# A change to a kernel

A Trainium2 kernel in raw Bass. Each change is traced through the code before it is run; then its result is given, and at the end why.

## The inputs

From the reference program:

~~~python
D_MODEL = 1024
BATCH = 1
SEQ = 512
DEPTH = 1
MIX_WIDTH = D_MODEL
CONV_WIDTH = D_MODEL // 2
CONV_GROUPS = 8
CONV_GROUP_DIM = CONV_WIDTH // CONV_GROUPS
CONV_KSIZE = 31
GMLP_WIDTH = MIX_WIDTH - CONV_WIDTH
GMLP_HEADS = 8
GMLP_HEAD_DIM = GMLP_WIDTH // GMLP_HEADS
CHUNK = 128
N_GROUPS = 4
EXPERTS_PER_GROUP = 8
N_EXPERTS = N_GROUPS * EXPERTS_PER_GROUP
TOP_K_INNER = 2
D_EXPERT = D_MODEL // 4
N_MOD = 6
EPS = 1e-6
kernel_name = "hybrid_conv_gmlp_hmoe_block"
_drawn_inputs = setup_inputs
def setup_inputs(seed: int = 0) -> dict:
    key = jax.random.key(seed)
    ks = jax.random.split(key, 24)
    f32 = jnp.float32
    L, D = DEPTH, D_MODEL
    n = lambda k, shape, s: jax.random.normal(k, shape, f32) * s
    return {
        "x": n(ks[0], (BATCH, SEQ, D), 1.0),
        "c": n(ks[1], (BATCH, D), 1.0),
        "w_ada": n(ks[2], (L, D, N_MOD * D), 0.5 * D ** -0.5),
        "b_ada": n(ks[3], (L, N_MOD * D), 0.01),
        "g_mix": 1.0 + n(ks[4], (L, D), 0.02),
        "w_in": n(ks[5], (L, D, 2 * MIX_WIDTH), D ** -0.5),
        "conv_w": n(ks[6], (L, CONV_KSIZE, CONV_WIDTH), CONV_KSIZE ** -0.5),
        "conv_b": n(ks[7], (L, CONV_WIDTH), 0.01),
        "conv_ln_g": 1.0 + n(ks[8], (L, CONV_GROUPS, CONV_GROUP_DIM), 0.02),
        "conv_ln_b": n(ks[9], (L, CONV_GROUPS, CONV_GROUP_DIM), 0.01),
        "sgu_ln_g": 1.0 + n(ks[10], (L, GMLP_HEADS, GMLP_HEAD_DIM), 0.02),
        "sgu_ln_b": n(ks[11], (L, GMLP_HEADS, GMLP_HEAD_DIM), 0.01),
        "sgu_w": n(ks[12], (L, GMLP_HEADS, CHUNK, CHUNK), CHUNK ** -0.5),
        "sgu_b": 1.0 + n(ks[13], (L, GMLP_HEADS, CHUNK), 0.1),
        "w_out": n(ks[14], (L, MIX_WIDTH, D), MIX_WIDTH ** -0.5),
        "g_ffn": 1.0 + n(ks[15], (L, D), 0.02),
        "w_coarse": n(ks[16], (L, D, N_GROUPS), D ** -0.5),
        "b_coarse": n(ks[17], (L, N_GROUPS), 0.01),
        "w_fine": n(ks[18], (L, N_GROUPS, D, EXPERTS_PER_GROUP), D ** -0.5),
        "b_fine": n(ks[19], (L, N_GROUPS, EXPERTS_PER_GROUP), 0.01),
        "w_gate": n(ks[20], (L, N_EXPERTS, D, D_EXPERT), D ** -0.5),
        "w_up": n(ks[21], (L, N_EXPERTS, D, D_EXPERT), D ** -0.5),
        "w_down": n(ks[22], (L, N_EXPERTS, D_EXPERT, D), D_EXPERT ** -0.5),
        "g_final": 1.0 + n(ks[23], (D,), 0.02),
    }
def setup_inputs(seed=0):
    import zlib
    import numpy as np
    out = dict(_drawn_inputs(seed))
    spreads = {}
    factors = {'b_ada': 4.465,
     'g_mix': 7.957,
     'conv_b': 8.0,
     'conv_ln_g': 8.0,
     'conv_ln_b': 64.0,
     'sgu_ln_g': 8.0,
     'sgu_ln_b': 8.0,
     'sgu_b': 3.194,
     'g_ffn': 5.961,
     'b_coarse': 8.0,
     'b_fine': 8.0,
     'g_final': 8.541}
    for name, (base, spread) in spreads.items():
        noise = np.random.default_rng([zlib.crc32(name.encode()), seed]).standard_normal(out[name].shape)
        drawn = base * np.exp(spread * noise) if base else spread * noise
        out[name] = __import__('jax').numpy.asarray(drawn.astype(out[name].dtype))
    for name, factor in factors.items():
        out[name] = (out[name] * factor).astype(out[name].dtype)
    return out
~~~

## The kernel

This version passes the check below. Parts that the changes do not touch are left out, as marked.

~~~python
from contextlib import ExitStack, contextmanager
import concourse.bass as bass
from concourse import mybir
P = 128
F32 = mybir.dt.float32
F16 = mybir.dt.float16
I32 = mybir.dt.int32
U32 = mybir.dt.uint32
ALU = mybir.AluOpType
ACT = mybir.ActivationFunctionType
AX_X = mybir.AxisListType.X
def build_block(nc, x, c, w_ada, b_ada, g_mix, w_in, conv_w, conv_b, conv_ln_g, conv_ln_b,
                sgu_ln_g, sgu_ln_b, sgu_w, sgu_b, w_out, g_ffn, w_coarse, b_coarse,
                w_fine, b_fine, w_gate, w_up, w_down, g_final, out):
    S, D = x.shape[1], x.shape[2]
    KC = D // P
    T = S // P
    CW = conv_w.shape[2]
    CT = CW // P
# ... lines 20 to 23 left out
    G = w_coarse.shape[2]
    EG = w_fine.shape[3]
    NE = G * EG
    DE = w_gate.shape[3]
    FC = DE // P
    NV = TAPS + 5 + 2
    HALF = D // 2
    SLOTS = 64
    NR = G + NE
    EPS = 1e-6
    RING = 6
    N_CONST = 6
    SLOT_W = 2 * KC * DE + FC * D
# ... lines 37 to 41 left out
    OOB = 2 * S * 2
    XG = 3
    assert (S, D, CW, HD, NE, DE, OOB) == (512, 1024, 512, 64, 32, 256, 2048)
    xn_rows = nc.dram_tensor("xn_rows", [S, D], F32).ap()
    y_rows = nc.dram_tensor("y_rows", [2 * 2 * S, HALF], F32).ap()
    with ExitStack() as ctx:
        def sb(name, shape, dt=F32):
            return ctx.enter_context(nc.sbuf_tensor(name, shape, dt))
        def sem(name):
            return ctx.enter_context(nc.semaphore(name))
        ps = ctx.enter_context(nc.psum_tensor("ps", [P, 8, HALF], F32))
        ring = sb("ring", [P, RING * SLOT_W])
        work = sb("work", [P, 12288])
        x_sb = sb("x_sb", [P, T, D])
        mod2 = sb("mod2", [P, HALF])
        ident = sb("ident", [P, P])
# ... lines 58 to 61 left out
        ones16 = sb("ones16", [P, P], F16)
# ... lines 63 to 74 left out
        tok_id = sb("tok_id", [P, T])
        stat = sb("stat", [P, 8, T])
        def ring_at(off, n):
            return ring[:, off:off + n]
# ... lines 79 to 81 left out
        bada_sb = ring_at(o, ROUNDS * HALF).rearrange("p (r n) -> p r n", r=ROUNDS)
        c_rep = ring_at(o + ROUNDS * HALF, KC * 32).rearrange("p (k m) -> p k m", k=KC)
        o = 2 * SLOT_W
        win_u = ring_at(o, KC * CW).rearrange("p (k n) -> p k n", k=KC)
        win_v = ring_at(o + 4096, KC * CW).rearrange("p (k n) -> p k n", k=KC)
        h_t = ring_at(o + 8192, KC * S).rearrange("p (k n) -> p k n", k=KC)
        o = 4 * SLOT_W
        win_a = ring_at(o, KC * CW).rearrange("p (k n) -> p k n", k=KC)
        win_g = ring_at(o + 4096, KC * CW).rearrange("p (k n) -> p k n", k=KC)
        y_pad = ring_at(o + 8192, CT * (S + PAD)).rearrange("p (i n) -> p i n", i=CT)
        v_sb = ring_at(o, T * CW).rearrange("p (t n) -> p t n", t=T)
        v_t = ring_at(o + 2048, CT * S).rearrange("p (i n) -> p i n", i=CT)
        w_sgu_t = ring_at(o + 4096, HEADS * P).rearrange("p (h n) -> p h n", h=HEADS)
        ln_sq = ring_at(o + 5120, S)
# ... lines 96 to 102 stand in the diff
        xn = work[:, 0:4096].rearrange("p (t n) -> p t n", t=T)
        sig = work[:, 4096:5120].rearrange("p (b n) -> p b n", b=2)
        w_sgu_raw = work[:, 5120:6144].rearrange("p (h n) -> p h n", h=HEADS)
        conv_raw = work[0:NV, 6144:6656]
        fine_raw = work[:, 6656:6912].rearrange("p (g k e) -> p g k e", g=G, k=KC)
        coarse_raw = work[:, 6912:6944].rearrange("p (k g) -> p k g", k=KC)
        tri = work[:, 6944:7072]
        mod01 = work[:, 0:2 * HALF].rearrange("p (r n) -> p r n", r=2)
        xg = work[:, 0:XG * D].rearrange("p (b k n) -> p b k n", b=XG, k=KC)
        xt = work[:, 3072:4096].rearrange("p (b k n) -> p b k n", b=2, k=KC)
# ... lines 113 to 116 left out
        picks = work[:, 5888:6400].bitcast(F16).rearrange("p (b t n) -> p b t n", b=2, t=T)
        o = [6400]
        def rt(n, dt=F32):
            a = work[:, o[0]:o[0] + n]
            o[0] += n
            return a if dt == F32 else a.bitcast(dt)
        coarse8 = rt(T * 8).rearrange("p (t n) -> p t n", t=T)
        top_c = rt(T * 8).rearrange("p (t n) -> p t n", t=T)
        top_ci = rt(T * 8, U32).rearrange("p (t n) -> p t n", t=T)
        c_exp = rt(T * 8).rearrange("p (t n) -> p t n", t=T)
        neg_max = rt(T)
        p_grp = rt(T)
        grp = rt(T)
        grp_hot = rt(T * G).rearrange("p (t g) -> p t g", t=T)
        fine_m = rt(T * NE).rearrange("p (t g e) -> p t g e", t=T, g=G)
        fine_s = rt(T * EG).rearrange("p (t e) -> p t e", t=T)
        top_f = rt(T * 8).rearrange("p (t n) -> p t n", t=T)
        top_fi = rt(T * 8, U32).rearrange("p (t n) -> p t n", t=T)
        gate_k = rt(2 * T).rearrange("p (k t) -> p k t", k=2)
        expert_k = rt(2 * T).rearrange("p (k t) -> p k t", k=2)
        e_diff = rt(T)
        hot0 = rt(T * NE).rearrange("p (t e) -> p t e", t=T)
# ... lines 139 to 145 stand in the diff
        block_info = rt(2 * NE, I32).rearrange("p (v e) -> p v e", v=2)
        row_idx_x = rt(2, U32)
        xg_x = rt(D).rearrange("p (k n) -> p k n", k=KC)
        xt_x = rt(KC * SLOTS).rearrange("p (k n) -> p k n", k=KC)
        gate_act_x, hid_x, hid_t_x = rt(P), rt(P), rt(P)
        y_exp_x = rt(HALF)
        picks_x = rt(T * P // 2, F16).rearrange("p (t n) -> p t n", t=T)
        assert o[0] <= 12288
        y_back = ring_at(0, T * 2 * D).rearrange("p (t k h n) -> p t k h n", t=T, k=2, h=2)
        acc = ring_at(T * 2 * D, 2 * D).rearrange("p (b n) -> p b n", b=2)
        gt2b = ring_at(T * 2 * D + 2 * D, D)
        gfin = ring_at(T * 2 * D + 3 * D, D)
        sq_junk = ring_at(T * 2 * D + 4 * D, D)
# ... lines 159 to 168 left out
        expert_in = [sem(f"expert_in{r}") for r in range(RING)]
        pool_consts = sem("pool_consts")
        pool_order = sem("pool_order")
# ... lines 172 to 174 left out
        dve_order = sem("dve_order")
# ... lines 176 to 211 left out
        conv_out = sem("conv_out")
        sgu_mixed = sem("sgu_mixed")
        sgu_out = sem("sgu_out")
        mix_done = sem("mix_done")
        x2_ready = sem("x2_ready")
# ... lines 217 to 223 stand in the diff
        h2_act = sem("h2_act")
        logits_done = sem("logits_done")
        logits_ready = sem("logits_ready")
        neg_max_ready = sem("neg_max_ready")
        c_exp_ready = sem("c_exp_ready")
        diff_ready = sem("diff_ready")
# ... lines 230 to 235 stand in the diff
        rows_ready = sem("rows_ready")
        gathered = [sem(f"gathered{b}") for b in range(XG)]
        xg_turned = sem("xg_turned")
        xt_ready = sem("xt_ready")
# ... lines 240 to 282 left out
        gate_dram = w_gate.rearrange("l e (p k) f -> (l e) p (k f)", k=KC)
        up_dram = w_up.rearrange("l e (p k) f -> (l e) p (k f)", k=KC)
# ... lines 285 to 301 stand in the diff
            blocks = eng.value_load(block_info[0:1, 0, bass.ds(e, 1)], min_val=0, max_val=S // SLOTS)
            with eng.If(blocks > 1):
                before = eng.value_load(block_info[0:1, 1, bass.ds(e, 1)], min_val=0, max_val=2 * S // SLOTS)
                with eng.Fori(1, blocks) as j:
                    yield before + j - 1
        @block.sync
        def _(sp):
            for t in range(T):
                sp.dma_start(x_sb[:, t, :], x_rows[t]).then_inc(x_in[t], 16)
            def ada_unit(n):
                b = n % ADA_BUFS
                if n >= ADA_BUFS:
                    sp.wait_ge(ada_used, n - ADA_BUFS + 1)
                r, k = n // KC, n % KC
                sp.dma_start(ada_buf(b), ada_v[:, k, r * ROUND:(r + 1) * ROUND]).then_inc(ada_in[b], 16)
            for n in range(KC):
                ada_unit(n)
            for q, dst, first in ((0, win_a, 0), (1, win_g, CW), (3, win_v, 3 * CW), (2, win_u, 2 * CW)):
                sp.dma_start(dst, win_dram[:, :, first:first + CW]).then_inc(win_in[q], 16)
            for n in range(KC, ROUNDS * KC):
                ada_unit(n)
            sp.wait_ge(z_done, 2 * CT)
            for h in range(HEADS):
                rows = slice(HD * (h % 2), HD * (h % 2) + HD)
                sp.dma_start(sgu_b_row[rows, h // 2, :], sgu_b[0, h:h + 1, :].to_broadcast([HD, P])
                             ).then_inc(sgu_rows_in, 16)
            sp.wait_ge(glu_ready, CT)
            sp.wait_ge(sgu_w_ready, 2)
            sp.wait_ge(router_packed, 1)
            sp.wait_ge(gt1_spread, 2)
            sp.wait_ge(mod_cols_in[0], 32)
            sp.dma_start(wout_sb, wout_dram).then_inc(wout_in, 16)
            sp.wait_ge(ada_used, ROUNDS * KC)
            sp.wait_ge(mod_rows_ready, ROUNDS)
            load_expert(sp, 0, 0, expert_in[0])
            load_expert(sp, 1, 1, expert_in[1])
            sp.wait_ge(z_done, 2 * CT + CT + T)
            load_expert(sp, 2, 2, expert_in[2])
            load_expert(sp, 3, 3, expert_in[3])
# ... lines 341 to 351 stand in the diff
                    sp.wait_ge(down_done, RING * i + r + 1)
                    load_expert(sp, e, r, expert_in[r])
            for e in range(NE - NE % RING, NE):
                sp.wait_ge(down_done, e - RING + 1)
                load_expert(sp, e, e % RING, expert_in[e % RING])
            sp.wait_ge(all_scattered, 1)
            back = y_rows.rearrange("(h k t p) n -> t k p h n", h=2, k=2, p=P)
            for t in range(T):
                for k in range(2):
                    sp.dma_start(y_back[:, t, k], back[t, k]).then_inc(y_in[t], 16)
            for t in range(T):
                sp.wait_ge(out_ready, t + 1)
                sp.dma_start(out_rows[t], x_sb[:, t, :]).then_inc(out_stored, 16)
            sp.wait_ge(out_stored, 16 * T)
        @block.gpsimd
        def _(pool):
            done = [0]
            def link(ins):
                ins.then_inc(pool_order, 1)
                done[0] += 1
                pool.wait_ge(pool_order, done[0])
            link(pool.memset(eps_col[:], EPS))
            link(pool.memset(ident[:], 1.0))
            pool.affine_select(out=ident[:], in_=ident[:], compare_op=ALU.is_equal, fill=0.0, base=0,
                               pattern=[[1, P]], channel_multiplier=-1).then_inc(norm_ready, 1)
            pool.memset(bada_sb, 0.0).then_inc(bada_zero, 1)
            pool.wait_ge(bada_zero, 1)
            bada_v = b_ada.rearrange("l (r q n) -> l r q n", q=4, n=HALF)
# ... lines 380 to 386 left out
            link(pool.affine_select(out=tri, in_=tri, compare_op=ALU.is_ge, fill=0.0, base=0,
                                    pattern=[[1, P]], channel_multiplier=-1))
            link(pool.memset(ones16[:], 1.0))
            link(pool.affine_select(out=before16[:], in_=ones16[:], compare_op=ALU.is_gt, fill=0.0, base=0,
                                    pattern=[[1, P]], channel_multiplier=-1))
            slot_i = slot_iota[:].bitcast(I32)
# ... lines 393 to 399 stand in the diff
            pool.memset(y_pad[:, :, 0:PAD], 0.0).then_inc(pool_consts, 1)
            pool.wait_ge(consts_in, 16 * N_CONST)
            link(pool.tensor_copy(w_router[:, :, 0:G], coarse_raw))
            for g in range(G):
                copied = pool.tensor_copy(w_router[:, :, G + g * EG:G + (g + 1) * EG], fine_raw[:, g])
# ... lines 405 to 410 stand in the diff
                    pool.wait_ge(xg_turned, e - XG + 1)
                pool.sem_inc(pool_go, 1)
                pool.indirect_dma_start(
                    xg[0:SLOTS, b3].rearrange("p k n -> p (k n)"), None, xn_rows,
                    bass.IndirectOffsetOnAxis(row_idx[0:SLOTS, b6, 0:1], 0),
                    bounds_check=S - 1, oob_is_err=False).then_inc(gathered[b3], 16)
            def scatter(e, b2, b6):
                pool.wait_ge(y_ready, e + 1)
                pool.sem_inc(pool_go, 1)
# ... lines 420 to 429 stand in the diff
                    pool.sem_inc(pool_go, 1)
                    pool.indirect_dma_start(
                        xg_x[0:SLOTS].rearrange("p k n -> p (k n)"), None, xn_rows,
                        bass.IndirectOffsetOnAxis(row_idx_x[0:SLOTS, 0:1], 0),
                        bounds_check=S - 1, oob_is_err=False).then_inc(ov_gathered, 16)
                    pool.wait_ge(ov_y, n + 1)
                    pool.sem_inc(pool_go, 1)
                    pool.indirect_dma_start(
                        y_rows, bass.IndirectOffsetOnAxis(row_idx_x[:, 1:2], 0), y_exp_x, None,
                        bounds_check=4 * S - 1, oob_is_err=False).then_inc(ov_scattered, 16)
# ... lines 440 to 457 left out
            for b in range(2):
                pool.wait_ge(scattered[b], 16 * NE // 2)
            pool.sem_inc(all_scattered, 1)
        @block.scalar
        def _(act):
            done = [0]
            def link(ins):
                ins.then_inc(act_order, 1)
                done[0] += 1
                act.wait_ge(act_order, done[0])
# ... lines 468 to 473 left out
            ):
                act.dma_start(conv_raw[row:row + src.shape[0]], src).then_inc(rows_in, 16)
# ... lines 476 to 487 left out
            for t in range(T):
                act.wait_ge(x_in[t], 16)
                link(act.activation(xn[:, t, :], x_sb[:, t, :], ACT.Square, accum_out=stat[:, 0, t:t + 1]))
                act.activation(stat[:, 1, t:t + 1], stat[:, 0, t:t + 1], ACT.Sqrt, bias=eps_col[:],
                               scale=1.0 / D).then_inc(x_root, 1)
# ... lines 493 to 511 left out
            def ln_square(n):
# ... lines 513 to 515 left out
                act.activation(ln_sq, ln_yc[:, n % 2, :], ACT.Square).then_inc(ln_squared, 1)
# ... lines 517 to 529 left out
            for n in range(2 * CT, 4 * CT):
# ... lines 531 to 541 left out
                if 9 <= n < 11:
                    act.wait_ge(gt1_spread, n - 8)
                    act.copy(gt1b[:, (n - 9) * HALF:(n - 8) * HALF], ps[:, 7, :]).then_inc(gt1_ready, 1)
# ... lines 545 to 550 left out
                if n + 1 < 8:
                    ln_square(n + 1)
            for i in range(CT):
# ... lines 554 to 577 stand in the diff
                               accum_out=p_grp[:, t:t + 1]).then_inc(c_exp_ready, 1)
            act.wait_ge(diff_ready, 1)
            act.activation(e_diff, e_diff, ACT.Exp).then_inc(diff_exp, 1)
            def turn_out(dst, bank, used, at, got):
                act.wait_ge(used, at)
                for k in range(KC):
                    last = act.activation(dst[:, k, :], ps[:, bank, k * SLOTS:(k + 1) * SLOTS], ACT.Identity,
                                          bias=mod_col[:, 0, k:k + 1], scale=a2_col[:, k:k + 1])
                last.then_inc(got, 1)
            def silu(dst, bank, used, at, got):
                act.wait_ge(used, at)
                act.activation(dst, ps[:, bank, 0:P], ACT.Silu).then_inc(got, 1)
            def y_out(dst, bank, used, at, got):
                act.wait_ge(used, at)
                act.copy(dst, ps[:, bank, :]).then_inc(got, 1)
            def expert_step(e, b2, first, last):
                if not last:
                    if not first:
                        act.wait_ge(gate_up_done, e)
                    turn_out(xt[:, 1 - b2], 1 - b2, xg_turned, e + 2, xt_ready)
# ... lines 598 to 600 left out
                if not first:
                    y_out(y_exp[:, 1 - b2, :], 6 - b2, down_done, e, y_ready)
                with extra_blocks(act, e) as n:
# ... lines 604 to 611 stand in the diff
            with act.Fori(0, 4) as i:
                for r in range(RING):
                    e = 3 + RING * i + r
                    act.wait_ge(scattered[r % 2], 16 * (3 * i + r // 2 + 1))
                    expert_step(e, (1 + r) % 2, False, False)
            for e in range(3 + 4 * RING, NE + 1):
                act.wait_ge(scattered[(e - 3) % 2], 16 * ((e - 3) // 2 + 1))
                if e < NE:
                    expert_step(e, e % 2, False, e == NE - 1)
                else:
                    y_out(y_exp[:, 1, :], 6, down_done, NE, y_ready)
            act.wait_ge(down_done, NE)
            act.dma_start(gfin, g_final.rearrange("(o d) -> o d", o=1).to_broadcast([P, D])
# ... lines 625 to 627 left out
            act.copy(gt2b[:, HALF:D], ps[:, 1, :]).then_inc(gt2_ready, 1)
            for t in range(T):
# ... lines 630 to 632 left out
                act.activation(acc[:, t % 2, :], y_back[:, t, 0].rearrange("p h n -> p (h n)"), ACT.Copy,
                               scale=gate_k[:, 0, t:t + 1]).then_inc(y0_scaled, 1)
                act.wait_ge(x3_ready, t + 1)
                link(act.activation(sq_junk, x_sb[:, t, :], ACT.Square, accum_out=stat[:, 4, t:t + 1]))
                act.activation(stat[:, 5, t:t + 1], stat[:, 4, t:t + 1], ACT.Sqrt, bias=eps_col[:],
                               scale=1.0 / D).then_inc(x3_root, 1)
        @block.vector
        def _(dve):
            done = [0]
            def link(ins):
                ins.then_inc(dve_order, 1)
                done[0] += 1
                dve.wait_ge(dve_order, done[0])
            dve.wait_ge(c_act_ready, 1)
            dve.tensor_copy(c_rep, c_col[:].unsqueeze(2).to_broadcast([P, KC, 32])).then_inc(c_rep_ready, 1)
# ... lines 648 to 655 left out
            def mod_rows(r, rows, bank):
                dve.wait_ge(ada_used, KC * (r + 1))
                dve.tensor_tensor(rows, ps[:, bank, :], bada_sb[:, r, :], ALU.add).then_inc(mod_rows_ready, 1)
# ... lines 659 to 669 left out
            dve.scalar_tensor_tensor(a1_col[:].rearrange("p (h j) -> p h j", h=2),
                                     mod1_nat[:, 1, :].rearrange("p (h j) -> p h j", h=2), 1.0,
                                     conv_c[:, :, TAPS + 5:TAPS + 7].rearrange("p j h -> p h j"),
                                     ALU.add, ALU.mult).then_inc(a1_ready, 1)
            dve.wait_ge(a1_ready, 1)
            dve.wait_ge(xnt_ready_dve, KC // 2)
            for k in range(0, KC, 2):
                dve.tensor_scalar(h_t[:, k, :], h_t[:, k, :], a1_col[:, k:k + 1], mod1_nat[:, 0, k:k + 1],
                                  ALU.mult, ALU.add).then_inc(h_dve, 1)
# ... lines 679 to 699 left out
            def ln_centre(n):
                src = v_t[:, n, :] if n < CT else y_cat[:, n - CT, :]
                dve.wait_ge(ln_mean, n + 1)
                dve.tensor_tensor(ln_yc[:, n % 2, :], src, ps[:, 5, :], ALU.subtract).then_inc(ln_centred, 1)
            def ln_norm(n):
                dst = v_t[:, n, :] if n < CT else y_cat[:, n - CT, :]
                dve.wait_ge(ln_rooted, n + 1)
                dve.reciprocal(ln_root, ln_root).then_inc(ln_rstd, 1)
                dve.wait_ge(ln_rstd, n + 1)
                dve.tensor_tensor(dst, ln_yc[:, n % 2, :], ln_root, ALU.mult).then_inc(ln_normed, 1)
            def sgu_weights(j):
                dve.wait_ge(sgu_w_turned, j + 1)
                dve.tensor_tensor(w_sgu_t[:, 4 * j:4 * j + 4, :],
                                  ps[:, 7, :].rearrange("p (h n) -> p h n", h=4),
                                  tri.unsqueeze(1).to_broadcast([P, 4, P]), ALU.mult).then_inc(sgu_w_ready, 1)
# ... lines 715 to 740 left out
            for i in range(CT):
                dve.wait_ge(sgu_mixed, 1)
                dve.wait_ge(sgu_rows_in, 16 * HEADS)
                bank = ps[:, i, :].rearrange("p (c n) -> p c n", c=T)
# ... lines 745 to 753 left out
            dve.scalar_tensor_tensor(a2_col[:], mod_col[:, 1, :], 1.0, gffn_col[:], ALU.add, ALU.mult
                                     ).then_inc(a2_ready, 1)
            dve.wait_ge(gt1_ready, 2)
            def residual(t):
                for h in range(2):
                    bank = 2 * (t % 2) + h
                    cols = slice(h * HALF, (h + 1) * HALF)
                    dve.wait_ge(mix_done, 2 * t + h + 1)
                    link(dve.tensor_tensor(ps[:, bank, :], ps[:, bank, :], gt1b[:, cols], ALU.mult))
                    dve.tensor_tensor(x_sb[:, t, cols], x_sb[:, t, cols], ps[:, bank, :], ALU.add
                                      ).then_inc(x2_ready, 1)
# ... lines 765 to 771 stand in the diff
                dve.wait_ge(a2_ready, 1)
                for k in range(KC // 2):
                    dve.tensor_scalar(y_cat[:, k, t * P:(t + 1) * P], ps[:, 4 + k // 4, (k % 4) * P:(k % 4 + 1) * P],
                                      a2_col[:, k:k + 1], mod_col[:, 0, k:k + 1], ALU.mult, ALU.add
                                      ).then_inc(h2_dve, 1)
            def logits_out(t):
                dve.wait_ge(logits_done, t + 1)
                dve.tensor_tensor(logits[:, t, :], ps[:, 6 + t % 2, 0:NR], b_router[:], ALU.add
# ... lines 780 to 789 stand in the diff
            for t in range(T):
                last = dve.max(top_c[:, t, :], coarse8[:, t, :])
            link(last)
            dve.tensor_scalar(neg_max, top_c[:, :, 0], -1.0, None, ALU.mult).then_inc(neg_max_ready, 1)
# ... lines 794 to 802 stand in the diff
            link(last)
            link(dve.reduce_sum(fine_s, fine_m.rearrange("p t g e -> p t e g"), AX_X))
# ... lines 805 to 807 left out
            dve.tensor_tensor(e_diff, top_f[:, :, 1], top_f[:, :, 0], ALU.subtract).then_inc(diff_ready, 1)
            for t in range(T):
# ... lines 810 to 856 stand in the diff
                                  ALU.is_equal).then_inc(got, 1)
            def rows(dst, used, at, got):
                dve.wait_ge(used, at)
                dve.tensor_scalar(dst, ps[:, 7, 0:2], row_off[:], None, ALU.add).then_inc(got, 1)
            def hidden(dst, act_in, bank, used, at, got):
                dve.wait_ge(used, at)
                dve.tensor_tensor(dst, act_in, ps[:, bank, P:2 * P], ALU.mult).then_inc(got, 1)
# ... lines 864 to 866 left out
            def step(e, b2, b6, first, pick_next, rows_next):
# ... lines 868 to 878 left out
                with extra_blocks(dve, e) as n:
                    past = place[:, :, bass.ds(e, 1)]
                    dve.tensor_scalar(past, past, -float(SLOTS), None, ALU.add).then_inc(ov_place, 1)
                    dve.wait_ge(ov_place, n + 1)
                    pick(e, picks_x, ov_picks)
                    dve.wait_ge(ov_free, n + 1)
# ... lines 885 to 897 stand in the diff
                for r in range(RING):
                    dve.wait_ge(scattered[r % 2], 16 * (3 * i + r // 2 + 1))
                    step(3 + RING * i + r, (3 + r) % 2, (3 + r + AHEAD) % RING, False, True, True)
            for e in range(3 + 4 * RING, NE):
                if e + AHEAD < NE:
                    dve.wait_ge(scattered[(e - 3) % 2], 16 * ((e - 3) // 2 + 1))
                step(e, e % 2, (e + AHEAD) % RING, False, e + AHEAD + 1 < NE, e + AHEAD < NE)
            dve.wait_ge(gt2_ready, 1)
            dve.wait_ge(gfin_in, 16)
            for t in range(T):
                a = acc[:, t % 2, :]
                dve.wait_ge(y0_scaled, t + 1)
                link(dve.scalar_tensor_tensor(a, y_back[:, t, 1].rearrange("p h n -> p (h n)"),
                                              gate_k[:, 1, t:t + 1], a, ALU.mult, ALU.add))
                link(dve.tensor_tensor(a, a, gt2b, ALU.mult))
                dve.tensor_tensor(x_sb[:, t, :], x_sb[:, t, :], a, ALU.add).then_inc(x3_ready, 1)
                dve.wait_ge(x3_root, t + 1)
                link(dve.reciprocal(stat[:, 6, t:t + 1], stat[:, 5, t:t + 1]))
                dve.scalar_tensor_tensor(x_sb[:, t, :], x_sb[:, t, :], stat[:, 6, t:t + 1], gfin,
                                         ALU.mult, ALU.mult).then_inc(out_ready, 1)
        @block.tensor
        def _(pe):
# ... lines 920 to 948 left out
            def z_tile(n):
                bank = n % 4
# ... lines 951 to 1031 left out
            for ch in range(T):
                for h in range(HEADS):
                    last = pe.matmul(ps[HD * (h % 2):HD * (h % 2) + HD, h // 2, ch * P:(ch + 1) * P],
                                     v_sb[:, ch, h * HD:(h + 1) * HD], w_sgu_t[:, h, :], start=True, stop=True,
                                     skip_group_check=True)
            last.then_inc(sgu_mixed, 1)
            ln_mean_of(2 * CT - 2)
# ... lines 1039 to 1064 stand in the diff
                pe.wait_ge(h2_dve, KC // 2 * (t + 1))
                for k in range(KC):
                    last = pe.matmul(ps[:, 6 + t % 2, 0:NR], y_cat[:, k, t * P:(t + 1) * P],
                                     w_router[:, k, :], start=(k == 0), stop=(k == KC - 1), skip_group_check=True)
                last.then_inc(logits_done, 1)
# ... lines 1070 to 1089 stand in the diff
                                     row_vals[:, t, bass.ds(e, 1), :].rearrange("p o v -> p (o v)"),
                                     start=(t == 0), stop=(t == T - 1), skip_group_check=True)
                last.then_inc(got, 1)
            def turn(src, bank, got):
                pe.sem_inc(tokens_here, 1)
                for k in range(KC):
                    last = pe.transpose(ps[:, bank, k * SLOTS:(k + 1) * SLOTS], src[0:SLOTS, k, :],
                                        ident[0:SLOTS, 0:SLOTS])
                last.then_inc(got, 1)
            def gate_up(src, bank, slot, got):
                w = ring[:, slot * SLOT_W:slot * SLOT_W + GU_W].rearrange("p (g k f) -> p g k f", g=2, k=KC)
                for k in range(KC):
                    for j in range(2):
                        last = pe.matmul(ps[SLOTS * j:SLOTS * (j + 1), bank, 0:2 * P].rearrange(
# ... lines 1104 to 1106 left out
            def turn_hidden(src, got):
                pe.transpose(ps[:, 4, 0:P], src, ident[:]).then_inc(got, 1)
            def down(src, bank, slot, got):
                w = ring[:, slot * SLOT_W + GU_W:(slot + 1) * SLOT_W].rearrange("p (c n) -> p c n", c=FC)
                for f in range(FC):
                    for j in range(2):
                        last = pe.matmul(ps[SLOTS * j:SLOTS * (j + 1), bank, :], src[:, f * SLOTS:(f + 1) * SLOTS],
                                         w[:, f, j * HALF:(j + 1) * HALF], start=(f == 0), stop=(f == FC - 1),
                                         skip_group_check=True)
                last.then_inc(got, 1)
            def step(e, b2, slot, b3, tokens, weights, first, y_free, find, nxt):
# ... lines 1118 to 1121 left out
                if nxt:
                    if not first:
                        pe.wait_ge(xt_ready, e)
                    pe.wait_ge(gathered[b3], tokens)
                    turn(xg[:, b3], 1 - b2, xg_turned)
                pe.wait_ge(xt_ready, e + 1)
                if not first:
                    pe.wait_ge(hid_ready, e)
                pe.wait_ge(expert_in[slot], weights)
# ... lines 1131 to 1138 left out
                with extra_blocks(pe, e) as n:
# ... lines 1140 to 1147 left out
                    turn(xg_x, b2, ov_turned)
                    pe.wait_ge(ov_xt, n + 1)
                    gate_up(xt_x, 3 - b2, slot, ov_gate_up)
                    pe.wait_ge(ov_hid, n + 1)
                    turn_hidden(hid_x, ov_hid_turned)
                    pe.wait_ge(ov_hid_t, n + 1)
# ... lines 1154 to 1160 stand in the diff
                    pe.wait_ge(rows_ready, e)
# ... lines 1162 to 1167 stand in the diff
                for r in range(RING):
                    s = (3 + r) % RING
                    step(3 + RING * i + r, (1 + r) % 2, s, (4 + r) % XG, 16 * (2 * i + (4 + r) // XG + 1),
                         48 * (i + (3 + r) // RING + 1), False, True, True, True)
            for e in range(3 + 4 * RING, NE):
                step(e, e % 2, e % RING, (e + 1) % XG, 16 * ((e + 1) // XG + 1), 48 * (e // RING + 1),
                     False, True, e + AHEAD < NE, e + 1 < NE)
            pe.wait_ge(y_ready, NE - 2)
            pe.wait_ge(hid_t_ready, NE)
            down(hid_t[:, (NE - 1) % 2], 6, (NE - 1) % RING, down_done)
# ... lines 1178 to 1200 left out
~~~

## The check

Each version is built for the chip and then run in the instruction-level simulator with its race detector on. The run must end, and the outputs must be finite and agree with the reference within bounds. A version can fail by a data race, a semaphore race, a deadlock, NaN or inf, wrong values, a read of memory that it has not written, or a refusal by the build. The simulator fills memory that was never written with NaN and refuses most reads of bytes that still belong to an earlier tile.

## Change 1, to the kernel above

~~~diff
--- before.py
+++ after.py
@@ -96,7 +96,7 @@
         sgu_b_row = ring_at(o + 6144, CT * P).rearrange("p (i n) -> p i n", i=CT)
         ln_yc = ring_at(o + 6656, 2 * S).rearrange("p (b n) -> p b n", b=2)
         ln_root = ring_at(o + 7680, S)
-        xn2 = ring_at(o + 10240, D).rearrange("p (k n) -> p k n", k=KC)
+        xn2 = ring_at(o + 8192, 2 * D).rearrange("p (b k n) -> p b k n", b=2, k=KC)
         gt1b = ring_at(o + 11264, D)
         wout_sb = work[:, 0:8192].rearrange("p (m n) -> p m n", m=KC)
         y_cat = work[:, 8192:12288].rearrange("p (m n) -> p m n", m=KC)
@@ -139,7 +139,6 @@
         hot1 = rt(T * NE).rearrange("p (t e) -> p t e", t=T)
         place = rt(T * NE).rearrange("p (t e) -> p t e", t=T)
         hot16 = rt(T * NE // 2, F16).rearrange("p (t e) -> p t e", t=T)
-        pre16 = rt((T + 1) * NE // 2, F16).rearrange("p (t e) -> p t e", t=T + 1)
         row_vals = rt(T * NE, F16).rearrange("p (t e v) -> p t e v", t=T, v=2)
         row_idx = rt(2 * RING, U32).rearrange("p (b v) -> p b v", v=2)
         blocks_f = rt(2 * NE).rearrange("p (v e) -> p v e", v=2)
@@ -217,7 +216,7 @@
         x2_squared = sem("x2_squared")
         x2_root = sem("x2_root")
         xn2_ready = sem("xn2_ready")
-        xn2_stored = sem("xn2_stored")
+        xn2_stored = [sem(f"xn2_stored{b}") for b in range(2)]
         xn2_turned = sem("xn2_turned")
         a2_ready = sem("a2_ready")
         h2_dve = sem("h2_dve")
@@ -230,6 +229,8 @@
         diff_exp = sem("diff_exp")
         hot_ready = sem("hot_ready")
         counted = sem("counted")
+        rows_from = sem("rows_from")
+        places_ready = sem("places_ready")
         routed = sem("routed")
         picks_ready = sem("picks_ready")
         rows_found = sem("rows_found")
@@ -285,17 +286,12 @@
         down_dram = w_down.rearrange("l e (c p) n -> (l e) p c n", p=P)
         def col_of(v):
             return v.rearrange("l (p k) -> (l p) k", k=KC)
-        def load_gate_up(eng, e, slot, done):
+        def load_expert(eng, e, slot, done):
             base = ring[:, slot * SLOT_W:(slot + 1) * SLOT_W]
             eng.dma_start(base[:, 0:GU_W // 2], gate_dram[e]).then_inc(done, 16)
             eng.dma_start(base[:, GU_W // 2:GU_W], up_dram[e]).then_inc(done, 16)
-        def load_down(eng, e, slot, done):
-            base = ring[:, slot * SLOT_W:(slot + 1) * SLOT_W]
             eng.dma_start(base[:, GU_W:SLOT_W].rearrange("p (c n) -> p c n", c=FC),
                           down_dram[e]).then_inc(done, 16)
-        def load_expert(eng, e, slot, done):
-            load_gate_up(eng, e, slot, done)
-            load_down(eng, e, slot, done)
         block = ctx.enter_context(nc.Block())
         @contextmanager
         def extra_blocks(eng, e):
@@ -341,11 +337,11 @@
             sp.wait_ge(conv_out, CT)
             sp.wait_ge(sgu_out, CT)
             load_expert(sp, 4, 4, expert_in[4])
-            load_gate_up(sp, 5, 5, expert_in[5])
             sp.wait_ge(xn2_turned, T)
-            sp.wait_ge(xn2_stored, 16 * T)
+            for b in range(2):
+                sp.wait_ge(xn2_stored[b], 16 * T // 2)
             sp.wait_ge(x2_ready, 2 * T)
-            load_down(sp, 5, 5, expert_in[5])
+            load_expert(sp, 5, 5, expert_in[5])
             with sp.Fori(0, (NE - RING) // RING) as i:
                 for r in range(RING):
                     e = RING + RING * i + r
@@ -393,7 +389,7 @@
             link(pool.iota(slot_i, pattern=[[0, 2], [1, SLOTS]], base=0, channel_multiplier=0))
             link(pool.tensor_copy(slot_iota[:], slot_i))
             tok_i = tok_id[:].bitcast(I32)
-            link(pool.iota(tok_i, pattern=[[P, T]], base=0, channel_multiplier=1))
+            link(pool.iota(tok_i, pattern=[[P, T]], base=-OOB, channel_multiplier=1))
             link(pool.tensor_copy(tok_id[:], tok_i))
             link(pool.memset(row_off[0:SLOTS, :], float(OOB)))
             link(pool.memset(row_off[SLOTS:P, :], float(OOB + 2 * S)))
@@ -405,6 +401,11 @@
                 if g < G - 1:
                     link(copied)
             copied.then_inc(router_packed, 1)
+            pool.wait_ge(mix_done, 2 * T)
+            pool.tensor_copy(row_vals[:, :, :, 0], tok_id[:].unsqueeze(2).to_broadcast([P, T, NE])
+                             ).then_inc(rows_from, 1)
+            link(pool.memset(xg, 0.0))
+            link(pool.memset(xg_x, 0.0))
             def gather(e, b3, b6, wait_buffer):
                 pool.wait_ge(rows_ready, e + 1)
                 if wait_buffer:
@@ -420,10 +421,12 @@
                 pool.indirect_dma_start(
                     y_rows, bass.IndirectOffsetOnAxis(row_idx[:, b6, 1:2], 0), y_exp[:, b2], None,
                     bounds_check=4 * S - 1, oob_is_err=False).then_inc(scattered[b2], 16)
-            pool.wait_ge(xn2_stored, 16 * T)
+            for b in range(2):
+                pool.wait_ge(xn2_stored[b], 16 * T // 2)
             for e in range(AHEAD + 1):
                 gather(e, e % XG, e % RING, e >= XG)
             pool.sem_inc(ov_free, 1)
+            pool.wait_ge(routed, 1)
             def extra(e):
                 with extra_blocks(pool, e) as n:
                     pool.wait_ge(ov_rows, n + 1)
@@ -554,24 +557,29 @@
                 act.wait_ge(ln_normed, CT + i + 1)
                 act.activation(y_cat[:, i, :], y_cat[:, i, :], ACT.Silu, bias=conv_c[:, i, TAPS + 2:TAPS + 3],
                                scale=conv_c[:, i, TAPS + 1:TAPS + 2]).then_inc(conv_out, 1)
-            for t in range(T):
+            def norm2(t):
+                row = xn2[:, t % 2].rearrange("p k n -> p (k n)")
                 act.wait_ge(x2_ready, 2 * t + 2)
-                if t >= 1:
-                    act.wait_ge(xn2_stored, 16 * t)
-                    act.wait_ge(xn2_turned, t)
-                link(act.activation(xn2.rearrange("p k n -> p (k n)"), x_sb[:, t, :], ACT.Square,
-                                    accum_out=stat[:, 2, t:t + 1]))
+                if t >= 2:
+                    act.wait_ge(xn2_stored[t % 2], 16)
+                    act.wait_ge(xn2_turned, t - 1)
+                link(act.activation(row, x_sb[:, t, :], ACT.Square, accum_out=stat[:, 2, t:t + 1]))
                 act.activation(stat[:, 3, t:t + 1], stat[:, 2, t:t + 1], ACT.Sqrt, bias=eps_col[:],
                                scale=1.0 / D).then_inc(x2_root, 1)
                 act.wait_ge(xn2_ready, t + 1)
-                act.dma_start(xn_rows[t * P:(t + 1) * P, :], xn2.rearrange("p k n -> p (k n)")
-                              ).then_inc(xn2_stored, 16)
+                act.dma_start(xn_rows[t * P:(t + 1) * P, :], row).then_inc(xn2_stored[t % 2], 16)
+            def h2_out(t):
                 act.wait_ge(xn2_turned, t + 1)
                 act.wait_ge(a2_ready, 1)
                 for k in range(KC // 2, KC):
                     act.activation(y_cat[:, k, t * P:(t + 1) * P], ps[:, 4 + k // 4, (k % 4) * P:(k % 4 + 1) * P],
                                    ACT.Identity, bias=mod_col[:, 0, k:k + 1], scale=a2_col[:, k:k + 1]
                                    ).then_inc(h2_act, 1)
+            norm2(0)
+            for t in range(T):
+                if t + 1 < T:
+                    norm2(t + 1)
+                h2_out(t)
             act.wait_ge(neg_max_ready, 1)
             for t in range(T):
                 act.activation(c_exp[:, t, 0:G], logits[:, t, 0:G], ACT.Exp, bias=neg_max[:, t:t + 1],
@@ -604,8 +612,8 @@
                     turn_out(xt_x, b2, ov_turned, n + 1, ov_xt)
                     silu(gate_act_x, 3 - b2, ov_gate_up, n + 1, ov_silu)
                     y_out(y_exp_x, 5 + b2, ov_down, n + 1, ov_y)
+            turn_out(xt[:, 0], 0, xg_turned, 1, xt_ready)
             act.wait_ge(routed, 1)
-            turn_out(xt[:, 0], 0, xg_turned, 1, xt_ready)
             expert_step(0, 0, True, False)
             for e in (1, 2):
                 expert_step(e, e % 2, False, False)
@@ -765,7 +773,7 @@
                 dve.wait_ge(x2_root, t + 1)
                 dve.wait_ge(x2_ready, 2 * t + 2)
                 link(dve.reciprocal(stat[:, 7, t:t + 1], stat[:, 3, t:t + 1]))
-                dve.tensor_scalar(xn2, x_sb[:, t, :].rearrange("p (n k) -> p k n", k=KC),
+                dve.tensor_scalar(xn2[:, t % 2], x_sb[:, t, :].rearrange("p (n k) -> p k n", k=KC),
                                   stat[:, 7, t:t + 1], None, ALU.mult).then_inc(xn2_ready, 1)
             def router_in(t):
                 dve.wait_ge(xn2_turned, t + 1)
@@ -780,10 +788,12 @@
                                   ).then_inc(logits_ready, 1)
             residual(0)
             for t in range(T):
-                router_in(t)
                 if t + 1 < T:
                     residual(t + 1)
-                logits_out(t)
+                if t >= 1:
+                    logits_out(t - 1)
+                router_in(t)
+            logits_out(T - 1)
             dve.wait_ge(logits_ready, T)
             link(dve.memset(coarse8, -3.0e38))
             link(dve.tensor_copy(coarse8[:, :, 0:G], logits[:, :, 0:G]))
@@ -794,9 +804,8 @@
             for t in range(T):
                 last = dve.max_index(top_ci[:, t, :], top_c[:, t, :], coarse8[:, t, :])
             link(last)
-            link(dve.tensor_copy(grp, top_ci[:, :, 0]))
             small = slot_iota[:, 0:G].unsqueeze(1).to_broadcast([P, T, G])
-            link(dve.tensor_tensor(grp_hot, small, grp.unsqueeze(2).to_broadcast([P, T, G]), ALU.is_equal))
+            link(dve.tensor_tensor(grp_hot, small, top_ci[:, :, 0:1].to_broadcast([P, T, G]), ALU.is_equal))
             for t in range(T):
                 last = dve.tensor_tensor(fine_m[:, t], logits[:, t, G:NR].rearrange("p (g e) -> p g e", g=G),
                                          grp_hot[:, t, :].unsqueeze(2).to_broadcast([P, G, EG]), ALU.mult)
@@ -810,47 +819,25 @@
                 last = dve.max_index(top_fi[:, t, :], top_f[:, t, :], fine_s[:, t, :])
             link(last)
             for k in range(2):
-                link(dve.tensor_copy(expert_k[:, k, :], top_fi[:, :, k]))
-                link(dve.scalar_tensor_tensor(expert_k[:, k, :], grp, float(EG), expert_k[:, k, :],
-                                              ALU.mult, ALU.add))
+                last = dve.scalar_tensor_tensor(expert_k[:, k, :], top_ci[:, :, 0], float(EG), top_fi[:, :, k],
+                                                ALU.mult, ALU.add)
+            link(last)
             wide = slot_iota[:, 0:NE].unsqueeze(1).to_broadcast([P, T, NE])
             for k, hot in enumerate((hot0, hot1)):
-                link(dve.tensor_tensor(hot, wide, expert_k[:, k, :].unsqueeze(2).to_broadcast([P, T, NE]),
-                                       ALU.is_equal))
-            link(dve.tensor_tensor(hot0, hot0, hot1, ALU.add))
-            link(dve.tensor_copy(hot16, hot0))
-            link(dve.memset(pre16[:, 0, :], 0.0))
-            for t in range(T):
-                last = dve.tensor_tensor(pre16[:, t + 1, :], pre16[:, t, :], hot16[:, t, :], ALU.add)
-                if t < T - 1:
-                    link(last)
-            last.then_inc(hot_ready, 1)
-            link(dve.tensor_scalar(stat[:, 0, :], tok_id[:], -float(OOB), None, ALU.add))
-            tok_b = stat[:, 0, :].unsqueeze(2).to_broadcast([P, T, NE])
-            link(dve.tensor_copy(row_vals[:, :, :, 0], tok_b))
-            link(dve.tensor_scalar(hot1, hot1, float(S), None, ALU.mult))
-            link(dve.tensor_tensor(row_vals[:, :, :, 1], hot1, tok_b, ALU.add))
+                last = dve.tensor_tensor(hot, wide, expert_k[:, k, :].unsqueeze(2).to_broadcast([P, T, NE]),
+                                         ALU.is_equal)
+            link(last)
+            dve.tensor_tensor(hot16, hot0, hot1, ALU.add).then_inc(hot_ready, 1)
+            dve.wait_ge(rows_from, 1)
+            dve.scalar_tensor_tensor(row_vals[:, :, :, 1], hot1, float(S), row_vals[:, :, :, 0], ALU.mult, ALU.add
+                                     ).then_inc(dve_order, 1)
+            done[0] += 1
             dve.wait_ge(counted, 1)
-            link(dve.scalar_tensor_tensor(place, ps[:, 7, 0:T * NE].rearrange("p (t e) -> p t e", t=T), 1.0, hot0,
+            dve.wait_ge(hot_ready, 1)
+            link(dve.scalar_tensor_tensor(place, ps[:, 7, 0:T * NE].rearrange("p (t e) -> p t e", t=T), 1.0, hot16,
                                           ALU.add, ALU.mult))
             link(dve.tensor_scalar(place, place, -1.0, None, ALU.add))
-            info = block_info[:, 0, :]
-            link(dve.tensor_scalar(info, ps[:, 7, T * NE:T * NE + NE], float(SLOTS - 1), None, ALU.add))
-            link(dve.tensor_scalar(info, info, 6, None, ALU.logical_shift_right))
-            link(dve.tensor_scalar(blocks_f[:, 0, :], info, -1.0, 0.0, ALU.add, ALU.max))
-            link(dve.tensor_tensor_scan(blocks_f[:, 1, :], blocks_f[:, 0, :], blocks_f[:, 0, :], 0.0,
-                                        ALU.add, ALU.bypass))
-            link(dve.tensor_tensor(blocks_f[:, 1, :], blocks_f[:, 1, :], blocks_f[:, 0, :], ALU.subtract))
-            link(dve.memset(xg, 0.0))
-            link(dve.memset(xg_x, 0.0))
-            dve.tensor_copy(block_info[:, 1, :], blocks_f[:, 1, :]).then_inc(routed, 1)
-            dve.wait_ge(c_exp_ready, T)
-            dve.wait_ge(diff_exp, 1)
-            link(dve.reciprocal(p_grp, p_grp))
-            link(dve.tensor_scalar(grp, e_diff, 1.0, None, ALU.add))
-            link(dve.reciprocal(grp, grp))
-            link(dve.tensor_tensor(gate_k[:, 0, :], grp, p_grp, ALU.mult))
-            link(dve.tensor_tensor(gate_k[:, 1, :], gate_k[:, 0, :], e_diff, ALU.mult))
+            dve.tensor_copy(blocks_f[:, 1, :], ps[:, 7, T * NE:T * NE + NE]).then_inc(places_ready, 1)
             iota_b = slot_iota[:].unsqueeze(1).to_broadcast([P, T, P])
             def pick(e, dst, got):
                 dve.tensor_tensor(dst, iota_b, place[:, :, bass.ds(e, 1)].to_broadcast([P, T, P]),
@@ -885,13 +872,29 @@
                     rows(row_idx_x, ov_found, n + 1, ov_rows)
                     hidden(hid_x, gate_act_x, 3 - b2, ov_silu, n + 1, ov_hid)
                     hidden_t(hid_t_x, ov_hid_turned, n + 1, ov_hid_t)
-            dve.wait_ge(routed, 1)
             for e in range(AHEAD + 1):
                 if e >= 2:
                     dve.wait_ge(rows_found, e - 1)
                 pick(e, picks[:, e % 2], picks_ready)
                 if e >= 1:
                     rows(row_idx[:, e - 1, :], rows_found, e, rows_ready)
+            info = block_info[:, 0, :]
+            dve.wait_ge(places_ready, 1)
+            link(dve.tensor_scalar(info, blocks_f[:, 1, :], float(SLOTS - 1), None, ALU.add))
+            link(dve.tensor_scalar(info, info, 6, None, ALU.logical_shift_right))
+            link(dve.tensor_scalar(blocks_f[:, 0, :], info, -1.0, 0.0, ALU.add, ALU.max))
+            link(dve.tensor_tensor_scan(blocks_f[:, 1, :], blocks_f[:, 0, :], blocks_f[:, 0, :], 0.0,
+                                        ALU.add, ALU.bypass))
+            dve.tensor_tensor(block_info[:, 1, :], blocks_f[:, 1, :], blocks_f[:, 0, :], ALU.subtract
+                              ).then_inc(routed, 1)
+            dve.wait_ge(c_exp_ready, T)
+            dve.wait_ge(diff_exp, 1)
+            link(dve.reciprocal(p_grp, p_grp))
+            link(dve.tensor_scalar(grp, e_diff, 1.0, None, ALU.add))
+            link(dve.reciprocal(grp, grp))
+            link(dve.tensor_tensor(gate_k[:, 0, :], grp, p_grp, ALU.mult))
+            link(dve.tensor_tensor(gate_k[:, 1, :], gate_k[:, 0, :], e_diff, ALU.mult))
+            dve.wait_ge(routed, 1)
             for e in range(3):
                 step(e, e % 2, (e + AHEAD) % RING, e < 2, True, True)
             with dve.Fori(0, 4) as i:
@@ -1039,26 +1042,25 @@
             ln_var_of(2 * CT - 2)
             ln_mean_of(2 * CT - 1)
             ln_var_of(2 * CT - 1)
-            def mix(t):
-                for h in range(2):
-                    bank = 2 * (t % 2) + h
-                    if t >= 2:
-                        pe.wait_ge(x2_ready, 2 * (t - 2) + h + 1)
-                    for m in (*range(CT, 2 * CT), *range(CT)):
-                        if m == 0 and t == 0 and h == 0:
-                            pe.wait_ge(conv_out, CT)
-                        last = pe.matmul(ps[:, bank, :], y_cat[:, m, t * P:(t + 1) * P],
-                                         wout_sb[:, m, h * HALF:(h + 1) * HALF], start=(m == CT),
-                                         stop=(m == CT - 1))
-                    last.then_inc(mix_done, 1)
-            def route(t):
+            def mix(t, h):
+                bank = 2 * (t % 2) + h
+                if t >= 2:
+                    pe.wait_ge(x2_ready, 2 * (t - 2) + h + 1)
+                for m in (*range(CT, 2 * CT), *range(CT)):
+                    if m == 0 and t == 0 and h == 0:
+                        pe.wait_ge(conv_out, CT)
+                    last = pe.matmul(ps[:, bank, :], y_cat[:, m, t * P:(t + 1) * P],
+                                     wout_sb[:, m, h * HALF:(h + 1) * HALF], start=(m == CT), stop=(m == CT - 1))
+                last.then_inc(mix_done, 1)
+            def turn_xn2(t):
                 pe.wait_ge(xn2_ready, t + 1)
                 if t >= 1:
                     pe.wait_ge(h2_act, KC // 2 * t)
                     pe.wait_ge(h2_dve, KC // 2 * t)
                 for k in range(KC):
-                    last = pe.transpose(ps[:, 4 + k // 4, (k % 4) * P:(k % 4 + 1) * P], xn2[:, k, :], ident[:])
+                    last = pe.transpose(ps[:, 4 + k // 4, (k % 4) * P:(k % 4 + 1) * P], xn2[:, t % 2, k, :], ident[:])
                 last.then_inc(xn2_turned, 1)
+            def route(t):
                 if t >= 2:
                     pe.wait_ge(logits_ready, t - 1)
                 pe.wait_ge(h2_act, KC // 2 * (t + 1))
@@ -1070,20 +1072,30 @@
             pe.wait_ge(sgu_out, CT)
             pe.wait_ge(wout_in, 16)
             pe.wait_ge(router_packed, 1)
-            mix(0)
-            mix(1)
-            mix(2)
-            route(0)
-            mix(3)
-            for t in range(1, T):
+            for t in range(2):
+                for h in range(2):
+                    mix(t, h)
+            for t in range(2, T):
+                mix(t, 0)
+                turn_xn2(t - 2)
+                mix(t, 1)
+                route(t - 2)
+            for t in range(T - 2, T):
+                turn_xn2(t)
                 route(t)
             pe.wait_ge(hot_ready, 1)
+            def count(tiles, lhs, t, start):
+                n = tiles.stop - tiles.start
+                return pe.matmul(ps[:, 7, tiles.start * NE:tiles.stop * NE], lhs,
+                                 hot16[:, t, :].unsqueeze(1).to_broadcast([P, n, NE]), start=start,
+                                 stop=(t == T - 1), skip_group_check=True)
             pe.matmul(ps[:, 7, 0:T * NE], before16[:], hot16.rearrange("p t e -> p (t e)"), start=True, stop=False,
                       skip_group_check=True)
-            pe.matmul(ps[:, 7, 0:T * NE], ones16[:], pre16[:, 0:T].rearrange("p t e -> p (t e)"), start=False,
-                      stop=True, skip_group_check=True)
-            pe.matmul(ps[:, 7, T * NE:T * NE + NE], ones16[:], pre16[:, T], start=False, stop=True,
-                      skip_group_check=True).then_inc(counted, 1)
+            for t in range(T):
+                if t < T - 1:
+                    count(slice(t + 1, T), ones16[:], t, False)
+                last = count(slice(T, T + 1), ones16[:], t, t == 0)
+            last.then_inc(counted, 1)
             def find_rows(e, src, got):
                 for t in range(T):
                     last = pe.matmul(ps[:, 7, 0:2], src[:, t, :],
@@ -1154,7 +1166,7 @@
                     down(hid_t_x, 5 + b2, slot, ov_down)
                     pe.wait_ge(ov_y, n + 1)
                     pe.sem_inc(ov_passed, 1)
-            pe.wait_ge(routed, 1)
+            pe.wait_ge(places_ready, 1)
             for e in range(AHEAD):
                 pe.wait_ge(picks_ready, e + 1)
                 if e:
@@ -1162,6 +1174,7 @@
                 find_rows(e, picks[:, e % 2], rows_found)
             pe.wait_ge(gathered[0], 16)
             turn(xg[:, 0], 0, xg_turned)
+            pe.wait_ge(routed, 1)
             for e in range(3):
                 step(e, e % 2, e, (e + 1) % XG, 16 * ((e + 1) // XG + 1), 48, e == 0, False, True, True)
             with pe.Fori(0, 4) as i:
~~~

### Trace

1. The hunks, in order.
   - `xn2` grows to two halves at `o + 8192` (2048 words), ending where `gt1b` starts.
   - `pre16` is dropped, so every later `rt` region moves down 80 words.
   - `xn2_stored` becomes two semaphores; `rows_from` and `places_ready` are new.
   - `load_expert` becomes one function; slot 5 is loaded only after the norm phase.
   - `tok_id` starts at -OOB. Pool now writes `row_vals[..., 0]` and zeroes `xg` and `xg_x` after `mix_done`.
   - Pool waits on both `xn2_stored` semaphores, and waits on `routed` later.
   - ACT splits into `norm2` and `h2_out`; its first `turn_out` moves before the `routed` wait.
   - DVE reorders its token loop, shortens the routing and moves the block counts after the first picks.
   - PE interleaves mix, turn and route, and counts with `count` in bank 7.

2. `xn2`. The two halves cover o+8192..o+10240, where o = 4*SLOT_W. SLOT_W = 2*8*256 + 2*1024 = 6144, so slot 4 is o..o+6144 and slot 5 is o+6144..o+12288. The halves lie in slot 5, as does `gt1b`. `load_expert(sp, 5, 5, ...)` follows `xn2_turned >= 4`, both `xn2_stored >= 32` and `x2_ready >= 8`, so every norm-phase reader has finished. The same bytes held `y_pad` (o+8192, 4*(512+PAD)). The conv reads it before `conv_out`, and mix 0 waits for `conv_out`, so the first `xn2` write, after `x2_ready >= 2`, comes later. This closes.

3. `xn2_stored` per half. For t=2, ACT waits `xn2_stored[0] >= 16` and `xn2_turned >= 1`; for t=3, `[1] >= 16` and turned 2. The second DMA on either semaphore is issued only after the first is complete, so 16 is unambiguous. The end waits are 16*4//2 = 32. DVE writes half t%2 after `x2_root >= t+1`, which follows those ACT waits. This closes.

4. Does the new loop order deadlock? PE runs mix(0), mix(1), mix(2,0), turn(0), mix(2,1), route(0), mix(3,0), turn(1), mix(3,1), route(1), turn(2), route(2), turn(3), route(3). DVE runs residual(0), residual(1), router_in(0), residual(2), logits_out(0), router_in(1), residual(3), logits_out(1), router_in(2), and so on. mix(2,0) needs `x2_ready >= 1`, from residual(0). turn(0) needs `xn2_ready >= 1`, also residual(0). route(0) needs `h2_dve >= 4`, from router_in(0), and `h2_act >= 4`, from `h2_out(0)`, which ACT reaches after norm2(1), whose residual(1) precedes. turn(1) then has xn2_ready 2. residual(3) needs mix_done 8, from mix(3,1), which waits x2_ready 4. No cycle appears.

5. Pool's new writes. The lines are `pool.wait_ge(mix_done, 2 * T)`, the copy into `row_vals`, then `link(pool.memset(xg, 0.0))` and `link(pool.memset(xg_x, 0.0))`. The only cross-engine wait between `router_packed` and them is mix_done 8, the end of mix(3,1). Which bytes of `work` do they touch?
   - `rt` starts at 6400. Running sizes: coarse8, top_c, top_ci, c_exp 4*32 = 128; neg_max, p_grp, grp 12 -> 140; grp_hot 16 -> 156; fine_m 128 -> 284; fine_s 32 -> 316; top_f, top_fi 64 -> 380; gate_k, expert_k 16 -> 396; e_diff 4 -> 400; hot0, hot1, place 384 -> 784; hot16 64 -> 848; row_vals 128 -> 976; row_idx 12 -> 988; blocks_f 64 -> 1052; block_info 64 -> 1116; row_idx_x 2 -> 1118; xg_x 1024 -> 2142.
   - `row_vals` is 7248..7376 and `xg` is 0..3072. Both lie inside `wout_sb` (0..8192), whose last reader is mix(3,1). They close on mix_done.
   - `xg_x` is 7518..8542. `y_cat = work[:, 8192:12288]`, with 512 words per chunk, so 8192..8542 is `y_cat[:, 0, 0:350]`.

6. Is `y_cat[:, 0, 0:350]` still live at mix_done 8? `router_in(t)` writes `y_cat[:, k, t*P:(t+1)*P]` for k = 0..3 on DVE, and `route(t)` reads all eight chunks on PE. For t=1 the k=0 columns are 128..255; for t=2 they are 256..383, of which 256..349 overlap.
   - PE issues route(1) after mix(3,1), and route(2) and turn(2) after that. Their reads come after the matmul that lets Pool go.
   - `router_in(1)` waits only for `xn2_turned >= 2` and `a2_ready`; turn(1) precedes mix(3,1), so its write can fall on either side of the memset.
   - `router_in(2)` waits for xn2_turned 3, signalled after mix(3,1).
   
   Is there another wait that holds Pool? Between `router_packed` and the memset only the mix_done wait and Pool's own `pool_order` links appear. The `logits_done`, `logits_ready` and `h2_dve` semaphores are not waited on there. The waits on `xn2_stored` and `rows_ready` come after the memset. In the old code the memsets sat on DVE after the routing, past `logits_ready >= T`; the move took that order away.

   So Pool's zero write of `xg_x` and DVE's writes and PE's reads of `y_cat[:, 0, ...]` are unordered. The Trainium skill's architecture page says that engines run in parallel and synchronize only through semaphores. This does not close: it is a data race on every schedule, whichever access lands first.

7. Operand legality of the memsets: GpSimd writing SBUF is allowed. The new `dve.tensor_copy(blocks_f[:, 1, :], ps[:, 7, ...])` has one PSUM input, as does the `place` instruction, whose second input `hot16` is in SBUF. Mixed integer and float reads of `top_ci` convert in the Vector engine. These close.

8. `count` in bank 7. The first matmul uses start=True on columns 0..127. For t=0, `count(slice(1, T), ...)` adds to 32..127 with start=False. Then `count(slice(T, T + 1), ones16[:], 0, True)` writes 128..159 with start=True in the same bank. The Trainium skill's PSUM page says that a first-matmul flag clears the written-bits of the whole 2 KiB bank over the quadrants written. The next matmul, t=1 on 64..127 with start=False, therefore overwrites the counts of tiles 2 and 3 instead of adding.

   Tile 2 then holds only tile 1's totals, so tokens of one expert in tile 2 share a place; tile 3 gets the totals of tiles 1 and 2. Shared places sum the row numbers in `find_rows`, so many rows of `y_rows` would not be scattered, and the load of `y_back` could bring in NaN. This is a second fault, later in the run: it follows all of the router phase.

9. DVE order after the count. `row_vals[..., 1]` bumps `dve_order` without its own wait, but the next `link`, on `place`, waits for the full count, and `places_ready` follows. PE waits for `places_ready` before `find_rows`, and before overwriting bank 7. `rows_from` covers Pool's half of `row_vals`. These close.

10. The later `routed` waits. ACT's early `turn_out` waits `xg_turned >= 1`, which PE signals before its own `routed` wait; DVE reaches the block counts after the picks for e = 0..AHEAD, which PE's `find_rows` loop serves. Pool waits for `routed` only after its first gathers. No cycle is seen in the printed lines.

11. Weighing. Two faults stand: the unordered memset of `xg_x` over live `y_cat` columns (step 6) and the cleared written-bits in bank 7 (step 8). The memset is met first, during route(1) and route(2), and no semaphore orders it, so the race detector has it on any schedule. The bank 7 fault would give wrong values or NaN later. The forecast is a data race.

Verdict before the run: it fails with a data race (chance of passing: 3 in 100).

### Result

The version failed with a data race.

~~~text
RaceCondition: Single-core race (core 0)
WRITE(work) without proper synchronization with prior op READ(work) which is PE instruction #427, but this WRITE is only synchronized with PE instructions through #426.
Prior Instruction I-4476 :  PE Matmult wait:S[h2_dve]>=8 out=[dt.float32@ps_set+3584:[[4096, 128], [1, 36]]] in=[dt.float32@w_router_set:[[288, 128], [1, 36]], dt.float32@work_set+8320:[[12288, 128], [1, 128]]] start_tensor_calc=True stop_tensor_calc=False tile_size=(128, 128) tile_position=(0, 0) 
Current Instruction I-306 :  PL Memset wait:S[pool_order]>=21 out=[dt.float32@work_set+7518:[[12288, 128], [1, 1024]]] mode=Const constant=0  update:S[pool_order]++1
~~~

## Trying a fix

Step 6 found it: the memset at work+7518, 1024 words, reaches 8541, and the matmul waiting h2_dve>=8 (route(1)) reads 8320..8447. Pool needs PE's last logits matmul, logits_done at T, which follows every h2_dve write. Step 8's bank 7 start flag is mended too.

~~~diff
--- before.py
+++ after.py
@@ -406,4 +406,5 @@
                              ).then_inc(rows_from, 1)
             link(pool.memset(xg, 0.0))
+            pool.wait_ge(logits_done, T)
             link(pool.memset(xg_x, 0.0))
             def gather(e, b3, b6, wait_buffer):
@@ -1095,5 +1096,5 @@
                 if t < T - 1:
                     count(slice(t + 1, T), ones16[:], t, False)
-                last = count(slice(T, T + 1), ones16[:], t, t == 0)
+                last = count(slice(T, T + 1), ones16[:], t, False)
             last.then_inc(counted, 1)
             def find_rows(e, src, got):
~~~

PE signals logits_done T only after all its y_cat reads, and those follow DVE's writes, so the memset is ordered. rows_from is raised before the new wait, so no cycle forms. In bank 7 only the before16 matmul now clears the bits; columns 128..159 are then overwritten once and added to. What remains is a fault that the early stop hid, such as the broadcast operand of count or the groups left without a stop flag. A pass is the likelier outcome. Chance of passing: 78 in 100.

The patched version passed the check.

The pass confirms that both edits together satisfy the check; the patched version was not run on a chip, and neither edit was run alone. The wait cures the race. The cause's "Pool needs PE's last logits matmul" asks one count too much: `xg_x` ends at column 349 of chunk 0 and tile 3 starts at 384, so `logits_done` 3 would do.

## Why change 1 failed

Pool's memset of `xg_x` waited only for `mix_done` 8, the end of `mix(3, 1)`, while `route(1)` and `route(2)` had still to read the columns of `y_cat` that it overlaps. Before the change the memset stood on DVE, after `dve.wait_ge(logits_ready, T)`, which covered all the router's reads.

A chip could be harmed too, since zeros can land on live router inputs of tiles 1 and 2 (not run).

The bank 7 edit removes the separate fault of step 8, which is not the one that the run reported.

The trace in hindsight. The forecast of a data race was right. Step 6 decided it, resting on step 5's layout, whose sums recount. One clause of step 1 is false: the new `xn2` ends at `o + 10240`, 1024 words before `gt1b` at `o + 11264`, not where `gt1b` starts; step 2 has the right end, and nothing rested on the slip.

Step 8's second fault recounts as well: after the second `start=True`, tile 2 keeps only tile 1's totals and tile 3 those of tiles 1 and 2. The failing run stopped before it could show, so its effects are not run. The patched version does not have it: every `count` now gets `start=False`.

That the patched version passes bears out steps 4 and 10 on the absence of a deadlock under the check.

To carry over. When a write moves to another engine or to an earlier point, add up its whole extent and check that the order it has there covers the earlier reads and writes of those bytes through every view that overlaps them, not just through the view that it mostly covers.
